# A change to a kernel

A Trainium2 kernel in Tile. Each change is traced through the code before it is run; then its result is given, and at the end why.

## The inputs

From the reference program:

~~~python
D_MODEL = 1024
BATCH = 1
SEQ = 1024
DEPTH = 1
D_MIX = D_MODEL
ATT_WIDTH = D_MIX // 2
SSD_WIDTH = D_MIX - ATT_WIDTH
HEAD_DIM = 64
N_Q_HEADS = ATT_WIDTH // HEAD_DIM
N_KV_HEADS = 2
Q_PER_KV = N_Q_HEADS // N_KV_HEADS
ROPE_AXIS_DIM = HEAD_DIM // 2
ROPE_THETA = 10000.0
Q_BLOCK = 128
GRID_W = 64
SSD_HEAD_DIM = 64
SSD_HEADS = SSD_WIDTH // SSD_HEAD_DIM
SSD_GROUPS = 2
HEADS_PER_GROUP = SSD_HEADS // SSD_GROUPS
D_STATE = 128
CONV_WIDTH = 5
CONV_CH = SSD_WIDTH + 2 * SSD_GROUPS * D_STATE
CHUNK = 128
N_DIRS = 2
D_FF = 2816
PLE_DIM = 256
N_NORMS = 4
ALPHA = (2.0 * DEPTH) ** 0.25
BETA = (8.0 * DEPTH) ** -0.25
SPLIT_SIZES = [N_Q_HEADS * HEAD_DIM, N_KV_HEADS * HEAD_DIM, N_KV_HEADS * HEAD_DIM,
               SSD_WIDTH, SSD_WIDTH, SSD_GROUPS * D_STATE, SSD_GROUPS * D_STATE,
               N_DIRS * SSD_HEADS]
IN_PROJ_WIDTH = sum(SPLIT_SIZES)
SPLIT_POINTS = [int(v) for v in np.cumsum(SPLIT_SIZES)[:-1]]
LN_EPS = 1e-5
RMS_EPS = 1e-6
~~~

The reference program's inputs, by name, type and shape:

~~~text
x: float32 [1, 1024, 1024]
p: float32 [1, 1, 1024, 256]
ln_g: float32 [1, 4, 1024]
ln_b: float32 [1, 4, 1024]
ffn1_w_in: float32 [1, 1024, 5632]
ffn1_w_out: float32 [1, 2816, 1024]
w_in: float32 [1, 1024, 2320]
q_norm: float32 [1, 64]
k_norm: float32 [1, 64]
conv_w: float32 [1, 5, 1024]
conv_b: float32 [1, 1024]
dt_bias: float32 [1, 2, 8]
a_log: float32 [1, 2, 8]
d_skip: float32 [1, 8]
ssd_norm: float32 [1, 512]
w_out: float32 [1, 1024, 1024]
ffn2_w_in: float32 [1, 1024, 5632]
ffn2_w_out: float32 [1, 2816, 1024]
ple_w: float32 [1, 256, 1024]
ple_gate_w: float32 [1, 1024, 1024]
ple_gate_b: float32 [1, 1024]
~~~

## The kernel

This version passes the check below. Parts that the changes do not touch are left out, as marked.

~~~python
import math
from contextlib import ExitStack, contextmanager
import numpy as np
import concourse.bass as bass
import concourse.tile as tile
from concourse import mybir
F32 = mybir.dt.float32
F32R = mybir.dt.float32r
BF16 = mybir.dt.bfloat16
AF = mybir.ActivationFunctionType
ALU = mybir.AluOpType
AX = mybir.AxisListType
PSUM = bass.MemoryType.PSUM
DRAM = bass.MemoryType.DRAM
P = 128
S = 1024
D = 1024
NT = S // P
# ... lines 19 to 30 left out
class Layer:
    def __init__(self, ctx, tc, I, out):
        self.ctx, self.tc, self.nc, self.I, self.out = ctx, tc, tc.nc, I, out
        self.const = ctx.enter_context(tc.tile_pool(name="const", bufs=1))
# ... lines 35 to 38 left out
        self.ring = ctx.enter_context(tc.tile_pool(name="ring", bufs=10))
        self.xp = ctx.enter_context(tc.tile_pool(name="xp", bufs=1))
        nc = self.nc
        self.ident = self.const.tile([P, P], F32, name="ident")
# ... lines 43 to 58 left out
        before = {}
# ... lines 60 to 67 left out
    def behind(self, engine):
        return self.tc.issue_after(self.last(engine))
    def lo(self, out, full, hi, eng=None):
        (eng or self.nc.vector).tensor_tensor(out=out, in0=full, in1=hi.bitcast(F32), op=ALU.subtract)
    def open_raw(self, ctx, n):
        self.rp = ctx.enter_context(self.tc.tile_pool(name="rawp", bufs=n, side="right"))
# ... lines 74 to 77 left out
    def split(self, src, n=512, pool=None, eng=None):
        return self.split_into((pool or self.ring).tile([P, 2, 512], F32R, name="blk"), src, n, eng)
# ... lines 80 to 94 left out
        V = self.nc.vector
        t = self.small.tile([P, 16], F32, name="rs_t")[:, :n]
        V.tensor_tensor(out=t, in0=r, in1=r, op=ALU.mult)
        V.tensor_tensor(out=t, in0=t, in1=v, op=ALU.mult)
        V.tensor_scalar(out=t, in0=t, scalar1=-0.5, scalar2=1.5, op0=ALU.mult, op1=ALU.add)
        V.tensor_tensor(out=r, in0=r, in1=t, op=ALU.mult)
# ... lines 101 to 107 left out
    def tok(self, xT, t, ks=range(KD)):
        h, c = t // 4, slice((t % 4) * P, (t % 4 + 1) * P)
# ... lines 110 to 143 left out
    def ln_apply(self, a, k, gb, n=1):
        V = self.nc.vector
        mv, r, h, t, s = k[:, 0:2], *(k[:, i:i + 1] for i in range(3, 7))
        ms = [slice(i * (D // n), (i + 1) * (D // n)) for i in range(n)]
# ... lines 148 to 150 left out
        V.scalar_tensor_tensor(out=t, in0=r, scalar=h, in1=r, op0=ALU.mult, op1=ALU.mult)
        V.scalar_tensor_tensor(out=s, in0=t, scalar=1.5, in1=r, op0=ALU.add, op1=ALU.mult)
# ... lines 153 to 156 left out
    def to_xT(self, a, xT, t):
        nc = self.nc
        ps = self.psb().rearrange("p (k t) -> p k t", t=P)
        for k in range(KD):
            nc.tensor.transpose(out=ps[:, k], in_=a[:, k * P:(k + 1) * P], identity=self.ident)
        c = slice((t % 4) * P, (t % 4 + 1) * P)
# ... lines 163 to 174 left out
    def turn_blocks(self, X, *blocks):
        ps = self.psb().rearrange("p (u k t) -> p u k t", u=2, t=P)
        for u, (_, _, src) in enumerate(blocks):
            for k in range(4):
                self.nc.tensor.transpose(out=ps[:, u, k], in_=src[:, k * P:(k + 1) * P], identity=self.ident)
        for u, (name, t, _) in enumerate(blocks):
            self.put(X, name, slice(0, 4), slice((t % 4) * P, (t % 4 + 1) * P), ps[:, u])
# ... lines 182 to 196 left out
    def ffn_first(self, X, tmp, sg, g, between=None, mid=None, end=None):
# ... lines 198 to 210 left out
    def right_sums(self, c, i, wo):
        nc, V = self.nc, self.nc.vector
        pool = c.enter_context(self.tc.tile_pool(name=f"wsum{i}", bufs=1))
        to = [self.dram.tile([4, P, 512], F32, name=f"wT{i}_{q}") for q in range(NP)]
        lo, hi = slice(0, 512), slice(512, 1024)
# ... lines 216 to 233 left out
        def step(n):
# ... lines 235 to 237 left out
            with self.behind(mybir.EngineType.SP):
# ... lines 239 to 242 left out
    def left_factors(self, i, tmp):
        nc, V = self.nc, self.nc.vector
        hS = [self.dram.tile([7, P, 512], F32, name=f"hS{i}_{j}") for j in range(NP)]
        lo, hi = slice(0, 512), slice(512, 1024)
# ... lines 247 to 268 left out
    def ffn_rest(self, X, tmp, to, blocks, p1, sg, between=None, G=None):
        nc = self.nc
        V, G, A = nc.vector, G or nc.gpsimd, nc.scalar
        b2, b1, b3, b22, b4 = blocks
        u2, u3, p5 = (tmp.tile([P, 512], F32, name=name) for name in ("u2", "u3", "p5"))
        V.tensor_tensor(out=u2, in0=p1, in1=self.product(b2, X["T2"]), op=ALU.add)
# ... lines 275 to 277 left out
        V.tensor_tensor(out=u3, in0=u2, in1=self.product(b3, X["T3"]), op=ALU.add)
        G.tensor_tensor(out=u2, in0=u2, in1=p5, op=ALU.add)
        G.tensor_tensor(out=p5, in0=u3, in1=p5, op=ALU.add)
        V.tensor_tensor(out=u3, in0=u3, in1=self.product(b22, X["T4"]), op=ALU.add)
        V.tensor_tensor(out=sg[:, 512:], in0=u2, in1=self.product(b4, X["B22"]), op=ALU.add)
        A.activation(out=sg, in_=sg, func=AF.Silu)
        V.tensor_tensor(out=sg[:, :512], in0=sg[:, :512], in1=u3, op=ALU.mult)
        V.tensor_tensor(out=sg[:, 512:], in0=sg[:, 512:], in1=p5, op=ALU.mult)
        to(sg)
    def ffn_h(self, X, wi, tmp, store, pre=(), done=0, aside=None, mark=None):
# ... lines 288 to 308 left out
    def ring_raw(self, src):
        r = self.ring.tile([P, 1024], F32, name="blk")
        self.nc.sync.dma_start(out=r, in_=src)
        return r
    def ffn_strassen(self, c, hS, wo, wT, acc, load, hooks, last):
        nc = self.nc
        V, A = nc.vector, nc.scalar
        mp = c.enter_context(self.tc.tile_pool(name="macc", bufs=1))
        scale = 0.5 / ALPHA
        lo, hi = slice(0, 512), slice(512, 1024)
# ... lines 319 to 323 left out
        def fetch(n):
            (k, right, _), j = products[n // NP], n % NP
            raws[n] = self.ring.tile([P, 2, 512], F32, name="blk")
            nc.sync.dma_start(out=raws[n][:, 0], in_=hS[j][k])
            nc.sync.dma_start(out=raws[n][:, 1], in_=right(j))
# ... lines 329 to 351 left out
        def behind(to):
            with self.behind(mybir.EngineType.SP):
                load(*C[to])
# ... lines 355 to 357 left out
        for p, (_, _, to) in enumerate(products):
# ... lines 359 to 363 left out
            for j in range(NP):
# ... lines 365 to 370 left out
                if (p, j) in loads:
                    behind(loads[p, j])
# ... lines 373 to 375 left out
                for q in range(4):
                    cut = slice(q * P, (q + 1) * P)
# ... lines 378 to 384 left out
            with self.in_order(mybir.EngineType.DVE):
# ... lines 386 to 389 left out
    def ffn_y(self, c, i, x, hS, wo, wT, weights, after=None):
# ... lines 391 to 393 left out
        pools = [c.enter_context(tc.tile_pool(name=f"acc{i}{side}", bufs=1, side=side)) for side in ("right", "left")]
# ... lines 395 to 423 left out
        def tables():
            with self.behind(mybir.EngineType.SP):
                lnp.extend(self.load_ln(i, tp, ("s1", "s2")))
        hooks[1, 7] = [tables]
# ... lines 428 to 435 left out
        with ExitStack() as c2:
            self.ffn_strassen(c2, hS, wo, wT, acc, load, hooks, last)
        self.rp = c.enter_context(tc.tile_pool(name=f"rawy{i}", bufs=2))
        return acc, new, blocks, tp, turn
    def begin(self, pool, tmp, spare):
        nc, I = self.nc, self.I
        V, A = nc.vector, nc.scalar
        self.eD = self.dram.tile([NT, P, D], F32, name="eD")
        a = slice(0, 512)
# ... lines 445 to 448 left out
        def loaded(src):
            r, b = first.pop(0), self.ring.tile([P, 2, 512], F32R, name="blk")
# ... lines 451 to 453 left out
        def ple_unit(i, t, n):
            c = slice((t % 4) * P, (t % 4 + 1) * P)
# ... lines 456 to 459 left out
            with self.behind(mybir.EngineType.SP):
# ... lines 461 to 472 left out
        nc.sync.dma_start(out=self.ident, in_=I["ident"])
# ... lines 474 to 557 left out
    def in_proj(self, c, xT):
        nc, tc, I = self.nc, self.tc, self.I
        vpool = c.enter_context(tc.tile_pool(name="qkv", bufs=1))
        V = vpool.tile([P, NT, NKV, 2, HD], F32R, name="V")
# ... lines 562 to 566 left out
        with ExitStack() as c2:
            self.qkv_part(c2, xT)
        with ExitStack() as c2:
            self.xn_pool, wk = (c2.enter_context(tc.tile_pool(name=n, bufs=2)) for n in ("xturn", "xwork"))
            prep = self.ssd_prep(c2.enter_context(tc.tile_pool(name="prep", bufs=1)))
            self.xbc_part(c2, wk, xT, prep)
# ... lines 573 to 601 left out
    def qkv_part(self, c, xT):
        nc, tc, I = self.nc, self.tc, self.I
        Q, K, V = self.qkv
        tabs = c.enter_context(tc.tile_pool(name="tabs", bufs=1))
        wk = c.enter_context(tc.tile_pool(name="qwork", bufs=2))
        cs = tabs.tile([P, NT, HD], F32, name="cs")
        sn = tabs.tile([P, NT, HD], F32, name="sn")
        nc.sync.dma_start(out=cs, in_=I["cs"])
        nc.sync.dma_start(out=sn, in_=I["sn"])
        dtb = self.bcast(tabs, "dtb", "dt_bias", 16)
        T = {}
        def tables(nm, scale):
            w = self.bcast(tabs, f"w_{nm}", f"{nm}n", HD)
            ws = self.bcast(tabs, f"ws_{nm}", f"{nm}ns", HD)
            T1 = tabs.tile([P, NT, HD], F32, name="T1")
            T2 = tabs.tile([P, NT, HD], F32, name="T2")
# ... lines 618 to 630 left out
        def rope(v, nh, m, ss, r, nm, t):
# ... lines 632 to 636 left out
            for a in range(2):
                o = slice(a * H2, (a + 1) * H2)
                i = slice((1 - a) * H2, (2 - a) * H2)
# ... lines 640 to 652 left out
        def kv_back(t, st):
# ... lines 654 to 656 left out
            def turn():
                pt = self.pss().rearrange("p (g j t) -> p g j t", g=NKV, j=2)
                for g in range(NKV):
                    for j in range(2):
                        nc.tensor.transpose(out=pt[:, g, j], in_=kd[:, g, j].rearrange("p a d -> p (a d)").bitcast(F32), identity=self.ident)
# ... lines 662 to 666 left out
        def q_back(t, st):
# ... lines 668 to 670 left out
            def turn():
                pt = self.psb().rearrange("p (h t) -> p h t", t=P)
                qv = qs.bitcast(F32)
                for hh in range(NQ):
                    nc.tensor.transpose(out=pt[:, hh], in_=qv[:, hh].rearrange("p a d -> p (a d)"), identity=self.ident)
# ... lines 676 to 689 left out
        tables("q", HD ** -0.5)
# ... lines 691 to 695 left out
        for t in range(NT):
            ps = self.kv(t, xT)
            step(t, ps, kv_front, kv_back)
            if t == 0:
                tables("k", 1.0)
# ... lines 701 to 715 left out
    def xbc_part(self, c, wk, xT, prep):
        nc, tc, I = self.nc, self.tc, self.I
        tabs = c.enter_context(tc.tile_pool(name="xtab", bufs=1))
        cw = tabs.tile([P, 8, 6], F32, name="cw")
# ... lines 720 to 722 left out
        def conv(j, a, ps, c, n, o0, o1, first):
            if first:
                m = slice(max(c, o0), min(c + n, o1))
                nc.scalar.activation(out=a[:, m], in_=ps[:, m.start - c:m.stop - c], func=AF.Identity, bias=cw[:, j, 5:6], scale=cw[:, j, 2:3])
            for tap in (0, 1, 3, 4):
                d = tap - 2
                o = slice(max(o0, c - d), min(o1, c + n - d))
                if o.start < o.stop:
                    nc.vector.scalar_tensor_tensor(out=a[:, o], in0=ps[:, o.start + d - c:o.stop + d - c], scalar=cw[:, j, tap:tap + 1], in1=a[:, o], op0=ALU.mult, op1=ALU.add)
        for j in range(8):
# ... lines 733 to 753 left out
            if j < 6:
                xn = self.xn_pool.tile([P, NT, P], F32, name="xn_t")
                def turn(half, a=a, xn=xn, j=j):
                    pt = self.pss().rearrange("p (c t) -> p c t", t=P)
                    for q in range(4):
                        cc = half * 4 + q
                        nc.tensor.transpose(out=pt[:, q], in_=a[:, cc * P:(cc + 1) * P], identity=self.ident)
# ... lines 761 to 776 left out
    def ssd_prep(self, wk):
        nc, tc, I = self.nc, self.tc, self.I
        V = nc.vector
        N16 = NT * 16
        def tmp(nm, dt=F32):
# ... lines 782 to 784 left out
        V.tensor_scalar(out=m, in0=x, scalar1=-1.0, scalar2=None, op0=ALU.mult)
        V.tensor_tensor(out=u, in0=m, in1=x, op=ALU.max)
        nc.scalar.activation(out=u, in_=u, func=AF.Exp, scale=-1.0)
        V.tensor_scalar(out=den, in0=u, scalar1=2.0, scalar2=None, op0=ALU.add)
        V.reciprocal(den, den)
        V.tensor_tensor(out=z, in0=u, in1=den, op=ALU.mult)
        V.tensor_tensor(out=z2, in0=z, in1=z, op=ALU.mult)
        V.tensor_scalar(out=p, in0=z2, scalar1=1.0 / 19, scalar2=None, op0=ALU.mult)
        for d in (17, 15, 13, 11, 9, 7, 5, 3):
            V.scalar_tensor_tensor(out=p, in0=p, scalar=1.0 / d, in1=z2, op0=ALU.add, op1=ALU.mult)
        V.scalar_tensor_tensor(out=p, in0=p, scalar=1.0, in1=z, op0=ALU.add, op1=ALU.mult)
        V.tensor_scalar(out=m, in0=x, scalar1=0.0, scalar2=None, op0=ALU.max)
        V.scalar_tensor_tensor(out=x, in0=p, scalar=2.0, in1=m, op0=ALU.mult, op1=ALU.add)
# ... lines 798 to 821 left out
        for d in range(2):
            j = slice(d * 8, d * 8 + 8)
# ... lines 824 to 827 left out
        V.tensor_tensor(out=self.sdt, in0=self.sdt, in1=self.dt, op=ALU.mult)
# ... lines 829 to 831 left out
        for d in range(2):
            nc.tensor.matmul(pr[0:64, d * P:(d + 1) * P], lhsT=adt[:, d].rearrange("p c h -> p (c h)"), rhs=tri[:, d], start=True, stop=True)
            nc.tensor.transpose(out=pl[0:64, d * P:(d + 1) * P], in_=ldt[:, d].rearrange("p c h -> p (c h)"), identity=self.ident)
        FT = [wk.tile([64, 2, P], F32, name=f"FT{i}") for i in range(2)]
        nc.scalar.copy(out=FT[0], in_=pr[0:64, 0:256].rearrange("p (d l) -> p d l", d=2))
        V.tensor_tensor(out=FT[1], in0=FT[0], in1=pl[0:64, 0:256].rearrange("p (d l) -> p d l", d=2), op=ALU.subtract)
# ... lines 838 to 845 left out
    def attention(self, c, mixT, aside):
        nc, tc = self.nc, self.tc
        Q, K, V = self.qkv
# ... lines 849 to 858 left out
                    st[qh, hp] = dict(
                        raw=ev.tile([P, 512], F32, name="a_raw", bufs=2),
                        rsum=self.small.tile([P, 2, 4], F32, name="rsum"))
                st[qh, hp, hh] = [[p.tile([P, 4, 512], F32R, name=n) for n in names] for p, names in (
                    ((pt_pool, ("pth0", "pth1")), (pt_pool, ("ptl0", "ptl1"))),
                    ((self.xp, ("xh01", "xl01")), (self.xp, ("xh11", "xl11"))))[hh]]
            q0 = qh * 512 + qt * P
            ps = self.psb()
            for n in range(2):
                for j in range(2):
                    nc.tensor.matmul(ps[:, n * 512:(n + 1) * 512], lhsT=Q[:, h, q0:q0 + P], rhs=K[:, h // 4, j, n * 512:(n + 1) * 512], start=j == 0, stop=j == 1)
            return ps
        def softmax(i, ps):
            qh, hp, hh = units[i // 4]
            qt = i % 4
            nm = self.small.tile([P, 1], F32, name="nm")
            nc.vector.tensor_reduce(out=nm, in_=ps, axis=AX.X, op=ALU.max, negate=True)
            pr = pp.tile([P, S], F32, name="pr")
            nc.scalar.activation(out=pr, in_=ps, func=AF.Exp, bias=nm, scale=1.0, accum_out=st[qh, hp]["rsum"][:, hh, qt:qt + 1])
            st[i] = pr
        def turn(i):
            qh, hp, hh = units[i // 4]
            qt = i % 4
            pth, ptl = st[qh, hp, hh]
            pr = st.pop(i)
            los = []
            for half in range(2):
                pt = self.pss().rearrange("p (k t) -> p k t", t=P)
                for k in range(4):
                    kk = half * 4 + k
                    nc.tensor.transpose(out=pt[:, k], in_=pr[:, kk * P:(kk + 1) * P], identity=self.ident)
                hi, lo = (x[half][:, :, qt * P:(qt + 1) * P] for x in (pth, ptl))
                nc.scalar.copy(out=hi, in_=pt)
                los.append((lo, pt, hi))
            return los
        def values(u, part):
            qh, hp, hh = units[u]
            g = (hp * 2 + hh) // 4
            pth, ptl = st[qh, hp, hh]
            if part == 0:
                st["po"] = self.pss()
            po = st["po"]
            for k in (2 * part, 2 * part + 1):
                vw = V[:, k, g].rearrange("p a d -> p (a d)")
                nc.tensor.matmul(po, lhsT=vw, rhs=pth[k // 4][:, k % 4], start=k == 0, stop=False)
                nc.tensor.matmul(po, lhsT=vw, rhs=ptl[k // 4][:, k % 4], start=False, stop=k == KD - 1)
            if part < 3:
                return
            del st[qh, hp, hh]
            raw, rsum = st[qh, hp]["raw"], st[qh, hp]["rsum"]
            tmp = ev.tile([64, 512], F32, name="a_tmp")
            nc.scalar.copy(out=tmp, in_=po[64:128])
            nc.vector.tensor_tensor(out=raw[hh * 64:(hh + 1) * 64], in0=po[0:64], in1=tmp, op=ALU.add)
            if hh:
                rinv = self.small.tile([P, 2, 4], F32, name="rinv")
                nc.vector.reciprocal(rinv, rsum)
                rx = ev.tile([P, 4, 2, 64], F32, name="rx")
                nc.gpsimd.tensor_copy(rx, rinv.rearrange("p h q -> p q h").unsqueeze(3).broadcast_to([P, 4, 2, 64]))
                st["norm"] = (qh, hp, rx, raw)
        def normalise():
            if "norm" not in st:
                return
            qh, hp, rx, raw = st.pop("norm")
            R = self.pss()
            for qt in range(4):
                nc.tensor.matmul(R[:, qt * P:(qt + 1) * P], lhsT=rx[:, qt].rearrange("p h d -> p (h d)"), rhs=self.ident, start=True, stop=True)
            nc.vector.tensor_tensor(out=raw, in0=raw, in1=R, op=ALU.mult)
            hi, lo = (x[:, hp] for x in mixT[qh][0])
            nc.gpsimd.tensor_copy(hi, raw)
            nc.gpsimd.tensor_tensor(out=lo, in0=raw, in1=hi.bitcast(F32), op=ALU.subtract)
        n = 4 * len(units)
        for i in range(n + 8):
            ps = scores(i) if i < n else None
            los = turn(i - 2) if 2 <= i < n + 2 else []
            if 6 <= i < n + 6:
                values((i - 6) // 4, (i - 6) % 4)
            if (i - 6) % 4 == 1:
                normalise()
            if ps is not None:
                softmax(i, ps)
# ... lines 939 to 945 stand in the diff
        xb = ld.tile([P, 768], F32, name="xb")
        self.nc.sync.dma_start(out=xb, in_=self.xbn[ch])
        bc = ld.tile([P, 4, P], F32, name="bc")
        self.nc.sync.dma_start(out=bc, in_=self.bcT[:, :, ch * P:(ch + 1) * P])
        return xb, bc
    @staticmethod
    def heads(ap):
        return ap.rearrange("p (h d) -> p h d", d=HD)
    @staticmethod
    def per_head(small):
        return small.unsqueeze(2).broadcast_to([P, 8, HD])
    def scale_heads(self, out, src, small):
        for h in range(8):
            o = slice(h * HD, (h + 1) * HD)
            self.nc.scalar.activation(out=out[:, o], in_=src[:, o], func=AF.Identity, scale=small[:, h:h + 1])
    def offdiag(self, pool, state, d, ch, bc, y):
        nc = self.nc
        po = self.pss()
        for g in range(2):
            nc.tensor.matmul(po[:, g * 256:(g + 1) * 256], lhsT=bc[:, 2 + g], rhs=state[:, g * 256:(g + 1) * 256], start=True, stop=True)
        t_ = pool.tile([P, 512], F32, name="toff")
        nc.vector.tensor_tensor(out=self.heads(t_), in0=self.heads(po), in1=self.per_head(self.eF[:, ch, d * 8:d * 8 + 8]), op=ALU.mult)
        nc.vector.tensor_tensor(out=y, in0=y, in1=t_, op=ALU.add)
    def next_state(self, pool, state, d, ch, xb):
        nc = self.nc
        xs = pool.tile([P, 512], F32, name="xs")
        self.scale_heads(xs, xb, self.sdt[:, ch, d * 8:d * 8 + 8])
        pS = self.pss()
        for g in range(2):
            nc.tensor.matmul(pS[:, g * 256:(g + 1) * 256], lhsT=xb[:, 512 + g * P:512 + (g + 1) * P], rhs=xs[:, g * 256:(g + 1) * 256], start=True, stop=True)
        new = pool.tile([P, 512], F32, name="state")
        if state is None:
            nc.vector.tensor_copy(new, pS)
        else:
            self.scale_heads(new, state, self.cd[:, ch, d * 8:d * 8 + 8])
            nc.vector.tensor_tensor(out=new, in0=new, in1=pS, op=ALU.add)
        return new
# ... lines 983 to 997 stand in the diff
            for i in range(3):
# ... lines 999 to 1017 stand in the diff
        ep = c.enter_context(tc.tile_pool(name="sexp", bufs=2))
        two = c.enter_context(tc.tile_pool(name="stwo", bufs=2))
        self.accr = c.enter_context(tc.tile_pool(name="accr", bufs=2))
        LT, RT, mask, idb, dsk = self.LT, self.RT, self.mask, self.idb, self.dsk
        for ch in (NT - 1, NT - 2):
            loaded[ch] = self.chunk(ch)
        def front(ch):
            if ch > 1:
                loaded[ch - 2] = self.chunk(ch - 2)
            xb, bc = loaded[ch]
            rt = RT[ch % 2]
            if ch < NT - 2:
                self.rows(ch)
            E = []
            for d in range(2):
                pD = self.psb()
                for n in range(2):
                    o = pD[:, n * 512:(n + 1) * 512]
                    nc.tensor.matmul(o, lhsT=idb, rhs=mask[:, d].unsqueeze(1).broadcast_to([P, 4, P]), start=True, stop=False)
                    nc.tensor.matmul(o, lhsT=LT[d][:, ch], rhs=rt[:, n * 4:n * 4 + 4], start=False, stop=True)
                e = ep.tile([P, 8, P], F32, name=("Ef", "Eb")[d], bufs=2 + d)
                nc.scalar.activation(out=e.rearrange("p a b -> p (a b)"), in_=pD, func=AF.Exp)
                E.append(e)
            pcb = self.pss()
            for g in range(2):
                nc.tensor.matmul(pcb[:, g * P:(g + 1) * P], lhsT=bc[:, g], rhs=bc[:, 2 + g], start=True, stop=True)
            cb = two.tile([P, 2, P], F32, name="cb")
            nc.scalar.copy(out=cb, in_=pcb[:, :256].rearrange("p (g l) -> p g l", g=2))
            return xb, bc, E, cb
        def mid(ch, xb, bc, E, cb):
            y = two.tile([P, 512], F32, name="y", bufs=3)
            V.tensor_tensor(out=self.heads(y), in0=self.heads(xb[:, :512]), in1=self.per_head(dsk), op=ALU.mult)
            V.tensor_tensor(out=E[1], in0=E[1], in1=E[0], op=ALU.add)
            W = E[1]
            for g in range(2):
                V.tensor_tensor(out=W[:, 4 * g:4 * g + 4], in0=W[:, 4 * g:4 * g + 4], in1=cb[:, g].unsqueeze(1).broadcast_to([P, 4, P]), op=ALU.mult)
            return W, y
        def back(ch, xb, bc, W, y):
            py = self.pss()
            for h in range(8):
                nc.tensor.matmul(py[:, h * HD:(h + 1) * HD], lhsT=W[:, h], rhs=xb[:, h * HD:(h + 1) * HD], start=True, stop=True)
            V.tensor_tensor(out=y, in0=y, in1=py, op=ALU.add)
            nc.sync.dma_start(out=self.yd[ch], in_=y)
        st = None
        F, B = {}, {}
        for i in range(NT + 2):
            ch = NT - 1 - i
            if ch >= 0:
                F[ch] = front(ch)
            if 0 <= ch + 1 < NT:
                c1 = ch + 1
                xb, bc, E, cb = F.pop(c1)
                B[c1] = (c1, xb, bc) + mid(c1, xb, bc, E, cb)
                if c1 == 0:
                    fillers.pop(i)()
                if st is not None:
                    self.offdiag(two, st, 1, c1, bc, B[c1][4])
                if c1 > 0:
                    st = self.next_state(two, st, 1, c1, xb)
            if ch + 2 < NT:
                back(*B.pop(ch + 2))
            if i in fillers:
                fillers[i]()
    def ssd_left(self, c, loaded, late, mixT, fillers):
        nc, tc = self.nc, self.tc
        V = nc.vector
        two = c.enter_context(tc.tile_pool(name="lwork", bufs=2))
        snorm = late.tile([P, 512], F32, name="snorm", bufs=1)
        nc.sync.dma_start(out=snorm, in_=self.I["ssd_norm"].broadcast_to([P, 512]))
        rest = {}
        def load(ch):
            if ch > 3:
                loaded[ch] = self.chunk(ch)
            y = two.tile([P, 512], F32, name="y2", bufs=4)
            nc.sync.dma_start(out=y, in_=self.yd[ch])
            zs = late.tile([P, 512], F32, name="zs")
            nc.sync.dma_start(out=zs, in_=self.zd[ch])
            rest[ch] = zs, y
        def turn(ch, y):
            pt = self.pss().rearrange("p (k t) -> p k t", t=P)
            for k in range(4):
                nc.tensor.transpose(out=pt[:, k], in_=y[:, k * P:(k + 1) * P], identity=self.ident)
            hi, lo = (x[:, :, (ch % 4) * P:(ch % 4 + 1) * P] for x in mixT[ch // 4][1])
# ... lines 1101 to 1105 left out
        for ch in range(NT):
# ... lines 1107 to 1124 left out
            for g in range(2):
                o = slice(g * 256, (g + 1) * 256)
# ... lines 1127 to 1135 left out
    def out_proj(self, t, half, wm, mixT, a):
        nc = self.nc
        for n in range(2):
            m = slice(n * 512, (n + 1) * 512)
            ps = self.pss()
            self.mm3(ps, [(x, (w[n][:, 0], w[n][:, 1])) for x, w in zip(self.tok(mixT, t, range(half * 4, half * 4 + 4)), wm)])
            nc.vector.scalar_tensor_tensor(out=a[:, m], in0=ps, scalar=1.0 / ALPHA, in1=a[:, m], op0=ALU.mult, op1=ALU.add)
    def gate(self, c, xT, turn, acc, wg, lnp):
        nc, tc, I = self.nc, self.tc, self.I
# ... lines 1145 to 1150 left out
        for t in range(NT):
            e = wk.tile([P, D], F32, name="ge")
            nc.sync.dma_start(out=e, in_=self.eD[t])
            blocks = [(0, 512), (512, 512)] if t < NT - 1 else [(0, 512), (512, 256), (768, 256)]
            for b, (start, size) in enumerate(blocks):
                m, cut = slice(start, start + size), slice(start % 512, start % 512 + size)
                n = start // 512
                ps = self.pss()[:, :size]
                self.mm3(ps, [(x, (w[:, 0, cut], w[:, 1, cut])) for x, w in zip(self.tok(xT, t), wg[n * 8:n * 8 + 8])])
                if b == 1:
                    turn(t + 4)
                s = wk.tile([P, 512], F32, name="gs")[:, :size]
                nc.vector.tensor_tensor(out=s, in0=ps, in1=gb[:, m], op=ALU.add)
                nc.scalar.activation(out=s, in_=s, func=AF.Sigmoid)
                nc.vector.tensor_tensor(out=s, in0=s, in1=e[:, m], op=ALU.mult)
                nc.vector.scalar_tensor_tensor(out=acc[t][:, m], in0=s, scalar=1.0 / ALPHA, in1=acc[t][:, m], op0=ALU.mult, op1=ALU.add)
            stats = self.ln_stats(acc[t], blocks[-1][1])
            if waiting:
                waiting.pop()()
            def apply(t=t, stats=stats):
                o = self.out[t * P:(t + 1) * P, :]
                self.ln_apply(*stats, lnp, 2 if t == NT - 1 else 1)
                for m in (slice(0, 512), slice(512, 1024)):
                    nc.sync.dma_start(out=o[:, m], in_=acc[t][:, m])
            waiting.append(apply)
        waiting.pop()()
    def dump(self, name, ap):
        if name in self.I.get("_dbg", {}):
            self.nc.sync.dma_start(out=self.I["_dbg"][name], in_=ap)
    def ffn_work(self, c, i, n=2):
        tc = self.tc
        one = c.enter_context(tc.tile_pool(name=f"fw{i}", bufs=1))
        out = c.enter_context(tc.tile_pool(name=f"fo{i}", bufs=3))
        class Work:
            def more(self):
                self.rest = c.enter_context(tc.tile_pool(name=f"fx{i}", bufs=1))
            def all(self):
                self.left = c.enter_context(tc.tile_pool(name=f"fl{i}", bufs=1))
            def tile(self, shape, dt, name):
                if name == "sg":
                    return out.tile(shape, dt, name=name)
                if name in ("h1", "h2"):
                    return self.left.tile(shape, dt, name=name)
                if name in ("u2", "u3", "p5", "h3"):
                    return self.rest.tile(shape, dt, name=name)
                return one.tile(shape, dt, name=name, bufs=n if name == "p1" else 1)
        return Work()
    def run(self):
        nc, tc, I = self.nc, self.tc, self.I
        stop = I.get("_stop", 99)
        pad = self.ctx.enter_context(tc.tile_pool(name="pad", bufs=1, side="right"))
        nc.gpsimd.memset(pad.tile([P, 8], F32, name="pad"), 0.0)
        rctx = ExitStack()
        self.open_raw(rctx, 5)
        y0 = self.dram.tile([NT, P, D], F32, name="y0")
        with ExitStack() as c:
            pool = c.enter_context(tc.tile_pool(name="xE", bufs=1))
            tmp = self.ffn_work(c, 0, 3)
            tmp.more()
            tmp.all()
            hS, store = self.left_factors(0, tmp)
            wpool, wT, steps = self.right_sums(c, 0, I["wo1"])
            with self.in_order(mybir.EngineType.Activation, mybir.EngineType.DVE):
                X, pre, blocks0 = self.begin(pool, tmp, wpool)
            mark = self.last(mybir.EngineType.DVE)
            self.ffn_rest(X, tmp, lambda h: store(0, h), blocks0, *pre[0], G=nc.vector)
            self.ffn_h(X, I["wi1"], tmp, store, pre, 1, steps, mark)
        with ExitStack() as c:
            rctx.close()
            def after(t, a):
                nc.sync.dma_start(out=y0[t], in_=a)
                if stop == 1:
                    nc.sync.dma_start(out=self.out[t * P:(t + 1) * P, :], in_=a)
            _, xT, self.wz, _, turn = self.ffn_y(c, 0, lambda t: I["x"][t * P:(t + 1) * P, :], hS, I["wo1"], wT, [I["wz"][k] for k in range(4)], after)
            self.z_part(c, xT, turn, lambda t: self.q_weights() if t == 4 else None)
            self.pop(8)
        rctx.close()
        if stop == 1:
            return
        self.open_raw(rctx, 2)
        dctx = ExitStack()
        self.decays = dctx.enter_context(tc.tile_pool(name="decays", bufs=1))
        tables = dctx.enter_context(tc.tile_pool(name="srows", bufs=1))
# ... lines 1234 to 1247 stand in the diff
        self.yd = self.dram.tile([NT, P, 512], F32, name="yd")
        wm = [[], []]
        def weights(half):
            if half:
                blocks = []
                for i in range(2):
                    for k in (4, 6):
                        r = self.rp.tile([P, 1024], F32, name="raw")
                        halves = [r[:, j * 512:(j + 1) * 512] for j in range(2)]
                        for j, h in enumerate(halves):
                            nc.sync.dma_start(out=h, in_=I["wm"][k + j, :, i * 512:(i + 1) * 512])
                        blocks += [self.split(h) for h in halves]
            else:
                blocks = blocks0
            wm[half].extend(zip(blocks[:4], blocks[4:]))
        def attention_half(t, a):
            nc.sync.dma_start(out=a, in_=y0[t])
            self.out_proj(t, 0, wm[0], mixT, a)
        sctx = ExitStack()
        late = sctx.enter_context(tc.tile_pool(name="slate", bufs=2))
        self.ld = sctx.enter_context(tc.tile_pool(name="sload", bufs=4))
        loaded = {}
        with ExitStack() as c:
            def spilled(t):
                a = self.accr.tile([P, D], F32, name="accr")
                attention_half(t, a)
                nc.sync.dma_start(out=y1[t], in_=a)
            weights(0)
            for h in range(2):
                mixT[h].append(self.unit(h, 1))
            self.ssd_right(c, loaded, {i: lambda t=t: spilled(t) for t, i in enumerate((0, 1, 8))})
        rctx.close()
        actx, lctx = ExitStack(), ExitStack()
        ap = actx.enter_context(tc.tile_pool(name="acc1", bufs=8, side="right"))
        lp = lctx.enter_context(tc.tile_pool(name="lnp1", bufs=1, side="right"))
        self.open_raw(rctx, 2)
        lnp = self.load_ln(1, lp)
        acc = {}
        junk = []
        def resident(t):
            acc[t] = ap.tile([P, D], F32, name="acc1")
            attention_half(t, acc[t])
            if t == NT - 1:
                weights(1)
        def mixed(t):
            if t < 3:
                acc[t] = ap.tile([P, D], F32, name="acc1")
                nc.sync.dma_start(out=acc[t], in_=y1[t])
            a = acc[t]
            self.out_proj(t, 1, wm[1], mixT, a)
            if t < 3 or t == NT - 1:
                stats = self.ln_stats(a)
            else:
                stats = self.ln_stats_act(a, junk[t % 2] if junk else lp.tile([P, 512], F32, name="xt2"))
            def apply():
                self.ln_apply(*stats, lnp, 2 if t == NT - 1 else 1)
                nc.sync.dma_start(out=y2[t], in_=a)
            if t < NT - 1:
                apply()
            return apply
        with ExitStack() as c:
            fillers = [lambda t=t: resident(t) for t in range(3, NT)] + [lambda t=t: mixed(t) for t in range(3)]
            self.ssd_left(c, loaded, late, mixT, fillers + [lambda: mixed(3), lambda: mixed(4)])
        sctx.close()
        dctx.close()
        rctx.close()
        with ExitStack() as xc:
            pool = xc.enter_context(tc.tile_pool(name="xE", bufs=1))
            X = {n: [pool.tile([P, 4, 512], F32R, name=f"xE{n}{j}") for j in "hl"] for n in ("T1", "T2", "T3")}
            X["B11"], X["B21"], X["B22"] = self.unit(0, 0), self.unit(0, 1), self.unit(1, 0)
            V = nc.vector
            lo, hi = slice(0, 512), slice(512, 1024)
            tmp = self.ffn_work(xc, 1, 3)
            junk.extend(tmp.tile([P, 512], F32, name=n) for n in ("s3", "s4"))
            def w(i, j, to=None):
                r = self.ring.tile([P, 1024], F32, name="blk") if to is None else to
                nc.sync.dma_start(out=r, in_=I["wi2"][i, j])
                return r
            g0, u0 = w(0, 0), w(0, 1)
            sgs = [tmp.tile([P, S], F32, name="sg") for f in range(3)]
# ... lines 1328 to 1367 left out
            def last_ln():
                with self.behind(mybir.EngineType.Activation), self.behind(mybir.EngineType.DVE):
# ... lines 1370 to 1374 left out
            with self.in_order(mybir.EngineType.Activation, mybir.EngineType.DVE):
# ... lines 1376 to 1394 left out
        with ExitStack() as c:
# ... lines 1396 to 1399 left out
def layer_kernel(tc, I, out):
    with ExitStack() as ctx:
        layer = Layer(ctx, tc, I, out)
        with layer.in_order(mybir.EngineType.PE):
            layer.run()
def host_arrays(inputs):
# ... lines 1406 to 1449 left out
    A["ident"] = np.eye(P, dtype=np.float32)
# ... lines 1451 to 1453 left out
    A["mask"] = c(np.stack([(1 - le) * np.float32(NEG), (1 - le.T) * np.float32(NEG)], 1))
    rows = np.zeros((59, 8, P), np.float32)
    for part in range(3):
        for h in range(8):
            rows[3 + part * 8 + h, h] = -1.0
            rows[35 + part * 8 + h, h] = -1.0
    A["rows"] = rows
# ... lines 1461 to 1471 left out
    arrays, I = {}, {}
    for name, a in host_arrays(inputs).items():
        arrays[f"in_{name}_dram"] = a
        I[name] = nc.dram_tensor(f"in_{name}_dram", a.shape, mybir.dt.from_np(a.dtype), kind="ExternalInput").ap()
# ... lines 1476 to 1480 left out
~~~

## The check

Each version is built for the chip and then run in the instruction-level simulator with its race detector on. The run must end, and the outputs must be finite and agree with the reference within bounds. A version can fail by a data race, a semaphore race, a deadlock, NaN or inf, wrong values, a read of memory that it has not written, or a refusal by the build. The simulator fills memory that was never written with NaN and refuses most reads of bytes that still belong to an earlier tile. Tile gives a tile its slot at its first write; tiles of one tag take their slots in the order in which the code first writes them, while other ready work may be reordered; a deadlock over slots is found when the kernel is built.

## Change 1, to the kernel above

~~~diff
--- before.py
+++ after.py
@@ -939,7 +939,7 @@
             for a in los:
                 self.lo(*a)
             if i >= 8 and aside:
-                with self.behind(mybir.EngineType.Activation):
+                with self.behind(mybir.EngineType.Activation), self.behind(mybir.EngineType.DVE):
                     aside.pop(0)()
     def chunk(self, ch):
         ld = self.ld
@@ -983,15 +983,16 @@
     def rows(self, ch):
         for d in range(2):
             self.nc.sync.dma_start(out=self.RT[ch % 2][32 * d:32 * d + 3], in_=self.sc[0][d, :, ch])
-    def ssd_tables(self, pool, tmp):
+    def ssd_tables(self, pool):
         nc, I, V = self.nc, self.I, self.nc.vector
         G = nc.gpsimd
         self.LT = LT = [pool.tile([P, NT, P], BF16, name=f"LT{d}") for d in range(2)]
         self.RT = [pool.tile([P, 8, P], BF16, name=f"RT{b}") for b in range(2)]
         self.mask = pool.tile([P, 2, P], BF16, name="mask")
         self.idb = pool.tile([P, P], BF16, name="idb")
-        mraw = tmp.tile([P, 2, P], F32, name="mraw")
-        nc.sync.dma_start(out=mraw, in_=I["mask"])
+        rraw, mraw = (self.ring.tile([P, 8, P], F32, name="blk") for n in range(2))
+        nc.sync.dma_start(out=rraw[:59], in_=I["rows"])
+        nc.sync.dma_start(out=mraw[:, :2], in_=I["mask"])
         for d in range(2):
             G.memset(LT[d], 0.0)
             G.memset(LT[d][32 * d:32 * d + 3], 1.0)
@@ -999,19 +1000,16 @@
                 nc.sync.dma_start(out=LT[d][32 * d + 3 + 8 * i:32 * d + 11 + 8 * i], in_=self.sc[1][d, i].rearrange("c h l -> h c l"))
         for b in range(2):
             G.memset(self.RT[b], 0.0)
-        for n in range(2):
-            hs = slice(4 * n, 4 * n + 4)
-            rraw = tmp.tile([59, 4, P], F32, name="rraw")
-            nc.sync.dma_start(out=rraw, in_=I["rows"][:, hs])
-            for b in range(2):
-                V.tensor_copy(self.RT[b][:59, hs], rraw)
-        for b in range(2):
-            self.rows(NT - 1 - b)
-        V.tensor_copy(self.mask, mraw)
-        V.tensor_copy(self.idb, self.ident)
         dsk = pool.tile([P, 16], F32, name="dsk")
         nc.sync.dma_start(out=dsk[:, :8], in_=I["d_skip"].broadcast_to([P, 8]))
         self.dsk = dsk[:, :8]
+        def turned(ch):
+            V.tensor_copy(self.RT[ch % 2][:59], rraw[:59])
+            self.rows(ch)
+        def masks():
+            V.tensor_copy(self.mask, mraw[:, :2])
+            V.tensor_copy(self.idb, self.ident)
+        return [lambda: turned(NT - 1), lambda: turned(NT - 2), masks]
     def ssd_right(self, c, loaded, fillers):
         nc, tc = self.nc, self.tc
         V = nc.vector
@@ -1234,14 +1232,14 @@
         with ExitStack() as c:
             self.in_proj(c, xT)
             rctx.close()
-            with ExitStack() as c2:
-                self.ssd_tables(tables, c2.enter_context(tc.tile_pool(name="stmp", bufs=1, side="right")))
+            with self.behind(mybir.EngineType.SP):
+                tabs = self.ssd_tables(tables)
             early = [self.ring_raw(I["wm"][k]) for k in range(4)]
             splits = [lambda i=i, r=r: blocks0.append(self.split(r[:, i * 512:(i + 1) * 512])) for i in range(2) for r in early]
             blocks0 = []
             mixT = [[self.unit(h, 0)] for h in range(2)]
             with ExitStack() as c2:
-                self.attention(c2, mixT, splits)
+                self.attention(c2, mixT, tabs + splits)
         self.open_raw(rctx, 2)
         y1 = self.dram.tile([NT, P, D], F32, name="y1")
         y2 = self.dram.tile([NT, P, D], F32, name="y2")
~~~

### Trace

1. The hunks in order.
 - Hunk 1, end of the loop in `attention`: the popped aside now also runs under `self.behind(mybir.EngineType.DVE)`.
 - Hunk 2, `ssd_tables`: the `tmp` argument goes. `mraw` [P,2,P] and two `rraw` [59,4,P] from pool "stmp" become two ring tiles [P,8,P] F32, tag "blk". The two loads are issued first.
 - Hunk 3: the copies into `RT`, the `rows` loads and the `mask`/`idb` copies move into three closures, which are returned. The `dsk` load stays.
 - Hunk 4, `run`: pool "stmp" on the right side goes; `ssd_tables` runs under `behind(SP)`; attention gets `tabs + splits`.

2. Shape and bytes. A [P,8,P] F32 tile is 8·128·4 = 4096 bytes per partition. The other "blk" tiles are [P,2,512] and [P,1024] of 4-byte elements, also 4096. The ring slot size is unchanged, and no pool grows. `I["rows"]` is [59,8,128], equal to `rraw[:59]`. `I["mask"]` was loaded into a [P,2,P] tile and now goes to `mraw[:, :2]`, the same shape. "stmp" disappears, so space only falls.

3. Ring slots: `bufs=10`. In source order, `rraw` and `mraw` take two, then `early = [self.ring_raw(I["wm"][k]) for k in range(4)]` takes four, then eight splits each allocate one through `split`. That is 2+4+8 = 14 first writes, in that order. Can the ring lock up?
 - After the six raw tiles, four slots remain to the ring if earlier holders are released. The `splits` comprehension is `for i in range(2) for r in early`: i=0 for r0..r3, then i=1 for r0..r3.
 - Splits 1 to 4 take the remaining four slots: 10 held. Split 5 (i=1, r0) needs a slot while r0 is still being read by that same split, so r0 cannot supply it.
 - `rraw` and `mraw` can: their last readers are `turned(NT - 2)` and `masks`, in positions 2 and 3 of the aside list, ahead of every split. Both are free by then. Split 5 takes one, r0 is released after it, split 6 takes the other, split 7 takes r0's slot, split 8 r1's.
 - Without the table tiles the count was 4 + 8 = 12 and went through in the same way. The count closes if the closures run before split 5, which list order gives.

4. Do earlier ring tiles stay live here? `in_proj` precedes; its weights go through `split` in lines left out, and its last readers are matmuls already written. `blocks0` for the FFN is consumed earlier. `self.wz` and the q weights are used in `z_part` and `in_proj`. Nothing printed keeps ring tiles live into or across attention except `rraw`, `mraw`, `early` and the blocks. Later readers of `blocks0` come in `weights(0)` after attention: eight blocks held, as before.

5. Count of asides. `units` is on a line left out; `raw` is per (qh, hp) and the units run over qh 2, hp 4, hh 2, giving 16, so n = 64 and the loop has 72 trips. `if i >= 8 and aside` pops one per trip from i=8: 3 + 8 = 11 pops, i = 8..18. All run. `blocks0` has 8 entries before `weights(0)` reads `blocks[:4]`, `blocks[4:]`.

6. `turned(ch)`: `V.tensor_copy(self.RT[ch % 2][:59], rraw[:59])`. NT-1 = 7 goes to RT[1], NT-2 = 6 to RT[0]. The old loop wrote both `b` from each half; each RT still receives all eight heads. fp32 to BF16 conversion on the Vector engine as before; start partition 0 on both sides.
 - `rows(ch)` then loads partitions 0:3 and 32:35 of RT by DMA, overwriting the zeros there. The order memset, copy, DMA is program order within one tile, tracked by Tile. In the old code the rows loads also came after both copies.
 - Host rows write at 3..26 and 35..58, leaving 0:3 and 32:35 to `rows`, consistent.
 - Rows 59..127 keep the memset zero. No unwritten byte is read: `rraw[:59]` is fully loaded, `mraw[:, :2]` likewise, and rraw rows 59 up are never read.

7. Is `self.sc` written before `rows` reads it? `sc` is built in `ssd_prep` within `in_proj`, earlier in program order; moving the read later keeps that. Its row reads for chunks 7 and 6 happen during attention, and nothing printed rewrites `sc`.

8. Who reads RT, mask and idb first? `front(7)` in `ssd_right`, after attention. `rt = RT[ch % 2]` with 7→RT[1], 6→RT[0], and `if ch < NT - 2: self.rows(ch)` refreshes from ch=5. All three closures were traced before. `dsk` is loaded immediately, and `self.dsk` is set before use.

9. The `behind` blocks. `issue_after(self.last(engine))` adds an edge from each instruction traced on that engine to its predecessor instruction. Could it make a cycle?
 - `behind(SP)` around `ssd_tables`: its SP loads queue after the last SP instruction already traced, all earlier in program order. The edge points backwards, so there is no cycle from the edge itself.
 - The loads of `rraw` and `mraw` need ring slots released by earlier tiles; those readers are earlier too. The LT loads need the memsets on GpSimd, and `sc` stores, which are earlier.
 - Hunk 1's DVE edge: closure DVE ops go after the last DVE op traced, which is `self.lo(*a)` of the same trip. That op depends on the PE transposes and the ACT copy of trip i, not on a later aside. No cycle.
 - `with self.behind(A), self.behind(DVE)` in one statement already stands in `last_ln`, so nesting is a form in use. At trip 8 a DVE and an ACT instruction have long been traced, so `last` is defined.

10. A cross-dependency through order: the PE is forced into program order. Does any attention PE op wait on the new closures? Scores, transposes, values and the matmuls of `normalise` read Q, K, V, `pr`, `pth`, `ptl`, `rx` and `self.ident`; none reads RT or ring blocks. The closures wait for DMA loads only. `turned`'s copy sits on DVE behind the `rraw` load; that load waits for a ring slot last read before attention. DVE then advances.

11. Does removing "stmp" shift a stack? It opened and closed within one `with` after `rctx.close()`, and `self.open_raw(rctx, 2)` comes after attention. Apart from the `pad` pool, the right side is merely left unused there; LIFO order holds.
 - Lifetime: "srows" tables live in `dctx`, open until after `ssd_left`, and the ring is a context-wide pool, so the closures touch open pools.

12. Closure binding: `turned` closes over `rraw`, `V`, `self`; the lambdas use constants NT-1 and NT-2, and `masks` uses `mraw`. The generator over `range(2)` unpacks to two tiles with explicit `name="blk"`. The `ring` tag is by name, as elsewhere. The inner `for n` leaks nothing used later, since the old `n`, `hs` loop is gone.

13. GpSimd memsets of LT at 0 and 32 are unchanged. DVE writing RT beside GpSimd work in `values` is ordered only where tiles overlap; they do not.

14. Weighing: the riskiest access is the fifth split's ring slot, with 14 allocations over 10 slots; it closes because `turned(NT - 2)` and `masks` precede every split and free two slots. No step leaves a fault standing; the remaining doubt is ring holders in omitted lines. The forecast is that it passes.

Verdict before the run: it passes the check (chance of passing: 84 in 100).

### Result

The version passed the check. It also gave the right result on a Trainium2 chip.

## Why change 1 passed

A near version produced NaN or inf:

~~~text
NonfiniteError: dt.float32@big_9631_set:[[1024, 128], [1, 1024]]_acted has 1081 nonfinite elements, 0.824737548828125%
~~~

From that version to this one:

~~~diff
--- before.py
+++ after.py
@@ -1004,11 +1004,11 @@
         nc.sync.dma_start(out=dsk[:, :8], in_=I["d_skip"].broadcast_to([P, 8]))
         self.dsk = dsk[:, :8]
-        def turned(b):
-            V.tensor_copy(self.RT[b][:59], rraw[:59])
-            self.rows(NT - 1 - b)
+        def turned(ch):
+            V.tensor_copy(self.RT[ch % 2][:59], rraw[:59])
+            self.rows(ch)
         def masks():
             V.tensor_copy(self.mask, mraw[:, :2])
             V.tensor_copy(self.idb, self.ident)
-        return [lambda: turned(0), lambda: turned(1), masks]
+        return [lambda: turned(NT - 1), lambda: turned(NT - 2), masks]
     def ssd_right(self, c, loaded, fillers):
         nc, tc = self.nc, self.tc
~~~

The easiest break is the order of two writes to one `RT` tile. `rows(ch)` loads partitions 0:3 and 32:35 of `RT[ch % 2]`, while the copy from `rraw` covers `[:59]`. The host `rows` array is zero there, because its -1.0 entries start at 3 and 35. A copy placed after the load therefore erases the loaded rows.

`turned(ch)` uses `RT[ch % 2]` for the copy and then calls `self.rows(ch)`, so both lines touch the same tile: 7 uses RT[1] and 6 uses RT[0]. Tile keeps overlapping traced writes to one tile in their order.

The near version paired `self.RT[b]` with `self.rows(NT - 1 - b)`. Its `turned(0)` copied RT[0] and loaded chunk 7's rows into RT[1]; `turned(1)` then copied zeros over those rows and loaded chunk 6 into RT[0]. `front(7)` does not reload, since `if ch < NT - 2` excludes 7, so its decay matmul lacked one term before `Exp`.

1081 of 131072 is 0.8247%. The rule comes from the code. The old code avoided this by making every copy before either `rows` load.

The trace in hindsight. The forecast was right. Step 6 decided it: 7 goes to RT[1], 6 to RT[0], and each tile gets copy, then DMA. Step 8 supplies the other half, that rows are reloaded only from ch=5.

Step 9 is false in "to its predecessor instruction": every edge goes to the one instruction that `self.last(engine)` gives at the block's start. Step 10 is false in "The closures wait for DMA loads only": the `RT` copies also follow `G.memset(self.RT[b], 0.0)` on GpSimd.

Step 5's 16 units and 72 trips rest on a left-out line, as do earlier ring holders in steps 4 and 10. The pass settles that the ring does not lock up and that the asides all run in time. Step 14 ranked the ring slot first; the near run shows the `RT` order was the live risk.

To carry over. When a loop of copies followed by a loop of partial loads is regrouped into one closure per buffer, check that the copy and the load in each closure index the same buffer, so that no later copy covers an earlier load.
